# A change to a kernel

A Trainium2 kernel in raw Bass. Each change is traced through the code before it is run; then its result is given, and at the end why.

## The inputs

From the reference program:

~~~python
D_MODEL = 2048
BATCH = 1
SEQ = 256
DEPTH = 1
CHUNK = 64
SB_HEADS = 8
SB_HEAD_DIM = 128
SB_WIDTH = SB_HEADS * SB_HEAD_DIM
SB_QBLOCK = 128
HG_HEADS = 8
HG_KEY_DIM = 128
HG_VAL_DIM = 128
HG_WIDTH = HG_HEADS * HG_KEY_DIM
HG_VWIDTH = HG_HEADS * HG_VAL_DIM
RMS_EPS = 1e-6
PEER_HEADS = 8
PEER_HALF = 128
PEER_QDIM = 2 * PEER_HALF
N_KEYS = 128
N_EXPERTS = N_KEYS * N_KEYS
PEER_TOPK = 16
PEER_TOKBLOCK = 128
DEEPNORM_ALPHA = (2.0 * DEPTH) ** 0.25
DEEPNORM_BETA = (8.0 * DEPTH) ** -0.25
LN_EPS = 1e-5
IN_SIZES = (SB_WIDTH, SB_WIDTH, SB_WIDTH,
            HG_WIDTH, HG_WIDTH, HG_VWIDTH, HG_VWIDTH,
            D_MODEL, D_MODEL)
IN_OFFSETS = tuple(int(v) for v in np.cumsum(IN_SIZES)[:-1])
D_IN = int(sum(IN_SIZES))
kernel_name = "hybrid_sb_hgrn2_peer_deepnorm_block"
_drawn_inputs = setup_inputs
def setup_inputs(seed: int = 0) -> dict:
    key = jax.random.key(seed)
    ks = jax.random.split(key, 20)
    def nrm(k, shape, scale):
        return jax.random.normal(k, shape, jnp.float32) * scale
    L = DEPTH
    return {
        "x": nrm(ks[0], (BATCH, SEQ, D_MODEL), 1.0),
        "c": nrm(ks[1], (BATCH, D_MODEL), 1.0),
        "w_ada": nrm(ks[2], (L, D_MODEL, 6 * D_MODEL), 0.5 * D_MODEL ** -0.5),
        "b_ada": nrm(ks[3], (L, 6 * D_MODEL), 0.01),
        "w_in": nrm(ks[4], (L, D_MODEL, D_IN), D_MODEL ** -0.5),
        "hg_lb_logits": nrm(ks[5], (DEPTH + 1, HG_WIDTH), 0.1),
        "hg_norm_g": 1.0 + nrm(ks[6], (L, HG_VWIDTH), 0.02),
        "w_branch_a": nrm(ks[7], (L, SB_WIDTH, D_MODEL), SB_WIDTH ** -0.5),
        "w_branch_b": nrm(ks[8], (L, HG_VWIDTH, D_MODEL), HG_VWIDTH ** -0.5),
        "w_out": nrm(ks[9], (L, D_MODEL, D_MODEL), DEEPNORM_BETA * D_MODEL ** -0.5),
        "ln1_g": 1.0 + nrm(ks[10], (L, D_MODEL), 0.02),
        "ln1_b": nrm(ks[11], (L, D_MODEL), 0.02),
        "peer_wq": nrm(ks[12], (L, D_MODEL, PEER_HEADS * PEER_QDIM), D_MODEL ** -0.5),
        "peer_subkeys": nrm(ks[13], (L, PEER_HEADS, 2, N_KEYS, PEER_HALF), PEER_HALF ** -0.5),
        "peer_u": nrm(ks[14], (L, N_EXPERTS, D_MODEL), D_MODEL ** -0.5),
        "peer_v": nrm(ks[15], (L, N_EXPERTS, D_MODEL), DEEPNORM_BETA),
        "ln2_g": 1.0 + nrm(ks[16], (L, D_MODEL), 0.02),
        "ln2_b": nrm(ks[17], (L, D_MODEL), 0.02),
    }
def setup_inputs(seed=0):
    import zlib
    import numpy as np
    out = dict(_drawn_inputs(seed))
    spreads = {}
    factors = {'hg_norm_g': 3.181, 'ln2_g': 2.899, 'ln2_b': 2.826}
    for name, (base, spread) in spreads.items():
        noise = np.random.default_rng([zlib.crc32(name.encode()), seed]).standard_normal(out[name].shape)
        drawn = base * np.exp(spread * noise) if base else spread * noise
        out[name] = __import__('jax').numpy.asarray(drawn.astype(out[name].dtype))
    for name, factor in factors.items():
        out[name] = (out[name] * factor).astype(out[name].dtype)
    return out
~~~

## The kernel

This version passes the check below. Parts that the changes do not touch are left out, as marked.

~~~python
# ... lines 1 to 3 stand in the diff
import concourse.bass as bass
from concourse import mybir
F32 = mybir.dt.float32
U32 = mybir.dt.uint32
ALU = mybir.AluOpType
ACT = mybir.ActivationFunctionType
AX_X = mybir.AxisListType.X
ds = bass.ds
P = 128
TOKENS = 256
BLOCKS = TOKENS // P
D_MODEL = 2048
KT = D_MODEL // P
HEADS = 8
HEAD_DIM = 128
COLS = 256
PAIRS = HEADS * HEAD_DIM // COLS
CHUNK = KT * COLS
# ... lines 22 to 24 left out
TOPK = 16
SLOTS = HEADS * TOPK
N_KEYS = 128
U_RING, V_RING = 4, 6
DENSE = 32
FIRST_DENSE = N_KEYS - DENSE
GATHERED = FIRST_DENSE * N_KEYS
BATCH = 512 // DENSE
BATCHES = TOKENS // BATCH
MASKS = 8
QUADS = 4
# ... lines 36 to 44 left out
EARLY_STEPS = KT // 2
# ... lines 46 to 57 left out
C_BEFORE = C_LATER + P
C_LEVELS = C_BEFORE + 3 * P
# ... lines 60 to 69 left out
    before = c[:, C_BEFORE:C_LEVELS].reshape(P, 3, P)
# ... lines 71 to 84 left out
        self.engine, self.sem, self.base, self.n = engine, sem, 0, 0
    def step(self, instruction):
        instruction.then_inc(self.sem, 1)
        self.n += 1
    def settle(self):
        self.engine.wait_ge(*self.reached())
    def reached(self):
        return self.sem, self.base + self.n
    def link(self, instruction):
        self.step(instruction)
        self.settle()
    @contextmanager
    def loop(self, count, steps):
        before = self.base + self.n
        with self.engine.Fori(0, count) as i:
            self.base, self.n = i * steps + before, 0
            yield i
            assert self.n == steps, (self.n, steps)
        self.base, self.n = before + count * steps, 0
def block_kernel(nc, consts, x_rows, x_t, cond_cols, ada_early, ada_late, bias_cols, bias_late, w_early, weights, lb_logits, norm_gain,
                 ln_rows, subkeys_t, expert_u, expert_v, dense_u, x_mid, out):
    with ExitStack() as ctx:
        def sb(name, shape, dt=F32):
            return ctx.enter_context(nc.sbuf_tensor(name, shape, dt))
        def sem(name):
            return ctx.enter_context(nc.semaphore(name))
        from_one = []
        def sem1(name):
            from_one.append(sem(name))
            return from_one[-1]
        arena = sb("arena", [P, 7 * CHUNK])
# ... lines 116 to 120 left out
        h2_t = arena[:, 6 * CHUNK:7 * CHUNK].rearrange("p (k t) -> p k t", k=KT)
        ln1 = arena[:, 4 * CHUNK:5 * CHUNK].rearrange("p (a n) -> p a n", a=2)
        buf_a = sb("buf_a", [P, CHUNK])
        h_t = buf_a[:].rearrange("p (k t) -> p k t", k=KT)
        xr = buf_a[:].rearrange("p (b n) -> p b n", b=BLOCKS)
# ... lines 126 to 129 left out
        h2 = buf_b[:].rearrange("p (b n) -> p b n", b=BLOCKS)
# ... lines 131 to 135 left out
        row = D_MODEL
# ... lines 137 to 144 stand in the diff
        cst = sb("cst", [P, C_END])
        ident, ones = cst[:, C_IDENT:C_ONES], cst[:, C_ONES:C_LATER]
        later = cst[:, C_LATER:C_BEFORE]
        before = cst[:, C_BEFORE:C_LEVELS]
# ... lines 149 to 172 left out
        gates = mod_rows[:, spare:spare + BLOCKS * SLOTS].rearrange("p (b s) -> p b s", b=BLOCKS)
# ... lines 174 to 178 left out
        work = sb("work", [P, WORK])
        at = [0]
        def part(n):
            at[0] += n
            assert at[0] <= WORK, at[0]
            return work[:, at[0] - n:at[0]]
# ... lines 185 to 200 left out
        sk = part(2048).rearrange("p (c n) -> p c n", c=2 * HEADS)
        pq_t = [part(512) for _ in range(2)]
        out_term = pq_t[0].rearrange("p (b n) -> p b n", b=BLOCKS)
        rest = part(256).rearrange("p (c n) -> p c n", c=2)
        cand = part(256).rearrange("p (a c) -> p a c", a=TOPK)
# ... lines 206 to 212 stand in the diff
        pos = sb("pos", [P, TOPK], U32)
        hilo = sb("hilo", [P, 2, TOPK], U32)
        expert = sb("expert", [P, BLOCKS, SLOTS], U32)
        late = pq_t[0][:, 0:256].rearrange("p (c n) -> p c n", c=2)
        act, gel, wgt = part(TOPK), part(TOPK), part(TOPK)
        wgt_q = part(TOPK)
# ... lines 219 to 224 stand in the diff
        s_const, s_x, s_cols = sem("const_loaded"), sem("x_loaded"), sem("cols_loaded")
        s_bias = sem("late_bias_loaded")
        loaded = [sem(f"slot{s}_loaded") for s in range(4)]
        used = [sem1(f"slot{s}_used") for s in range(4)]
        ada_loaded = [sem(f"ada{s}_loaded") for s in range(2)]
        ada_used = [sem1(f"ada{s}_used") for s in range(2)]
        dve_step, act_step = sem("vector_steps"), sem("scalar_steps")
        early_loaded = [sem(f"early{s}_loaded") for s in range(2)]
        early_used = [sem1(f"early{s}_used") for s in range(2)]
# ... lines 234 to 240 left out
        s_hq, s_hv, s_eg, s_g, s_x3 = sem("hq_ready"), sem("hv_ready"), sem("g_exp"), sem1("g_ready"), sem("factors")
        s_lv, s_lvr, s_sc = sem("level_products"), sem("levels_read"), sem1("hgrn_scores")
        s_cr, s_crr, s_o, s_rs = sem("cross_products"), sem("cross_ready"), sem("o_products"), sem("rstd_ready")
        s_on, s_tr, s_bt = sem("o_normed"), sem("o_transposed"), sem1("hgrn_ready")
        s_ea, s_eb, s_a, s_am, s_bm = sem1("ga_exp"), sem1("gb_exp"), sem("branch_a"), sem1("a_merged"), sem1("b_merged")
        s_mm, s_row, s_mg = sem("mod_row_products"), sem1("mod_rows_ready"), sem1("merged_ready")
        s_xr, s_ln, s_sk = sem("x_rows_loaded"), [sem("ln1_loaded"), sem("ln2_loaded")], sem("subkeys_loaded")
        s_cen = sem("rows_read")
        s_x1, s_mid, s_xq = sem("x_mid_ready"), sem("x_mid_stored"), sem("x_quads_loaded")
# ... lines 250 to 263 stand in the diff
        v_used = [sem1(f"v{s}_used") for s in range(V_RING)]
        s_gel, s_wgt, s_out = sem("gelu_ready"), sem("spread_weights_ready"), sem("out_stored")
        block = ctx.enter_context(nc.Block())
        halves = [slice(0, D_MODEL // 2), slice(D_MODEL // 2, D_MODEL)]
        def wait_alone(engine, sem, value):
            engine.wait_ge(sem, value)
            engine.nop(nofuse=True)
        F_ATTN = (4, 4, 4, 4)
        F_HGRN = tuple(n + m * 2 for n, m in zip(F_ATTN, (1, 1, 1, 0)))
        F_GATE = tuple(n + PAIRS for n in F_HGRN)
# ... lines 274 to 294 stand in the diff
            sp.dma_start(cols[:, 128:160], bias_cols).then_inc(s_cols, 16)
            sp.dma_start(logits, lb_logits).then_inc(s_cols, 16)
            sp.dma_start(norm_col, norm_gain).then_inc(s_cols, 16)
            for g in range(EARLY_STEPS):
                for a in range(2):
                    n = 2 * g + a
                    s = n % 4
                    sp.wait_ge(used[s], 1 + n // 4)
                    sp.dma_start(arena[:, s * CHUNK:(s + 1) * CHUNK], ada_early[n * P:(n + 1) * P, :]).then_inc(loaded[s], 16)
# ... lines 304 to 350 left out
        def _(pool):
# ... lines 352 to 368 left out
            def gather_row(table, indices, n, e, slots, row_used, row_loaded):
                row = n * TOPK + e
# ... lines 371 to 373 left out
                pool.indirect_dma_start(slots[row % ring], None, table,
                                        bass.IndirectOffsetOnAxis(ap=indices[:, n // HEADS, column:column + 1], axis=0),
                                        bounds_check=GATHERED - 1, oob_is_err=False)\
                    .then_inc(row_loaded[row % ring], 16)
            def gather_u(n, e):
                gather_row(expert_u, expert, n, e, u_slot, u_used, u_loaded)
            def gather_v(n, e):
                gather_row(expert_v, expert_q, n, e, v_slot, v_used, v_loaded)
            for b in range(BLOCKS):
                pool.wait_ge(s_x1, b + 1)
                pool.dma_start(x_mid[b * P:(b + 1) * P, :], xr[:, b]).then_inc(s_mid, 16)
# ... lines 385 to 402 stand in the diff
        def _(act_e):
# ... lines 404 to 406 left out
            run(cond_sig, cond_in, ACT.Exp, scale=-1.0).then_inc(s_sig, 1)
            act_e.wait_ge(s_cond, 1)
            run(logits, logits, ACT.Exp).then_inc(s_sig, 1)
# ... lines 410 to 489 left out
            for b in range(BLOCKS):
                act_e.wait_ge(s_std, b + 1)
                me.link(run(ln_log[b], ln_mv[b][:, 0:1], ACT.Copy, scale=-1.0))
# ... lines 493 to 510 stand in the diff
            def rstd_of_groups(turn, first, last):
                act_e.wait_ge(s_spread, turn + 1)
# ... lines 513 to 520 stand in the diff
                run(row_t[:, t], ps[:, 6, 0:P], ACT.Copy)
                run(col_t[:, t], ps[:, 6, P:2 * P], ACT.Copy)
                run(minus_col_t[:, t], ps[:, 6, P:2 * P], ACT.Copy, scale=-1.0)
                run(gate_t[:, t], ps[:, 6, 2 * P:3 * P], ACT.Copy)
                run(minus_gate_t[:, t], ps[:, 6, 2 * P:3 * P], ACT.Copy, scale=-1.0).then_inc(s_slot, 1)
            def mask_cols(t):
                if t >= MASKS:
                    act_e.wait_ge(s_gmm, t - MASKS + 1)
                act_e.wait_ge(s_slot, t // P + 1)
# ... lines 530 to 557 stand in the diff
                rstd_of_groups(1 + g, QUADS + g, QUADS + g + 1)
        LEVEL_BANKS = (3, 5, 0, 3)
        @block.tensor
        def _(pe):
            mm = nc.tensor.matmul
            def project_t(bank, slot, rhs, tiles=KT, first=0, halves=range(2)):
                for c in halves:
                    for k in range(tiles):
                        last = mm(ps[:, bank, c * TOKENS:(c + 1) * TOKENS], ring[slot][:, first + k, c * P:(c + 1) * P],
                                  rhs[:, k, :], start=(k == 0), stop=(k == tiles - 1))
                return last
# ... lines 569 to 575 left out
            for g in range(EARLY_STEPS):
# ... lines 577 to 581 left out
                for k in range(2):
                    pe.wait_ge(s_h, 2 * g + k + 1)
                    for c in range(EARLY_TILES):
                        first, end = g == 0 and k == 0, g == EARLY_STEPS - 1 and k == 1
# ... lines 586 to 717 left out
            for i in range(2):
                for s in range(4):
# ... lines 720 to 722 left out
                    project_rows(s, s, merged_t).then_inc(used[s], 1)
                    if i == 0:
                        spread_mod_rows(((4, 5, 6), (7, 8), (9, 10), (11, 12))[s])
            for b in range(BLOCKS):
                pe.wait_ge(s_h2, b + 1)
                for g in range(4):
                    if b:
                        pe.wait_ge(s_h2t, (b - 1) * 4 + g + 1)
                    for k in range(4):
                        last = nc.tensor.transpose(ps[:, 4 + g, k * P:(k + 1) * P], h2[:, b, (4 * g + k) * P:(4 * g + k + 1) * P], ident)
# ... lines 733 to 751 stand in the diff
                pe.wait_ge(v_loaded[row % V_RING], 16 * (row // V_RING + 1))
                for j in range(QUADS):
                    last = mm(ps[j * GROUP:(j + 1) * GROUP, n // HEADS * QUADS + g, :], spread_w[n % 2][:, e, :],
                              v_slot[row % V_RING][:, j * QCOLS:(j + 1) * QCOLS],
                              start=n % HEADS == 0 and e % QUADS == 0, stop=False, skip_group_check=True)
                last.then_inc(v_used[row % V_RING], 1)
            def mean_of_quads(turn, groups, column, source, ready, done):
                pe.wait_ge(ready, turn + 1)
                for a in groups:
                    last = mm(ps[:, a, column:column + 1], mean_quads, source[:, a:a + 1], start=True, stop=True, skip_group_check=True)
                last.then_inc(done, 1)
            def means(turn, groups):
# ... lines 764 to 771 stand in the diff
                    pe.wait_ge(dense_loaded[a % 2], 16 * (a // 2 + 1))
                    if a > 1:
                        pe.wait_ge(s_dact, a - 1)
                tile = dense_slot[a % 2].rearrange("p (k j) -> p k j", k=KT)
                for k in range(4 * q, 4 * q + 4):
                    last = mm(ps[:, 4 + a % 2, 0:TOKENS], tile[:, k, :], h2_t[:, k, :], start=k == 0, stop=k == KT - 1)
                if q == 3:
                    last.then_inc(dense_used[a % 2], 1)
# ... lines 780 to 792 left out
            def transpose_choice(b):
# ... lines 794 to 797 left out
                nc.tensor.transpose(ps[:, 6, 2 * P:3 * P], gates[:, b, :], ident).then_inc(s_tok, 1)
            def spread_gates(t):
                i = t // BATCH
                if t % BATCH == 0:
                    pe.wait_ge(s_rowm, i + 1)
                    if i > 1:
                        pe.wait_ge(s_dw, i - 1)
                if t % 2 == 0:
                    pe.wait_ge(s_col, t // 2 + 1)
                else:
# ... lines 808 to 815 stand in the diff
                    pe.wait_ge(s_gt, BLOCKS * HEADS)
                    for b in range(BLOCKS):
                        transpose_choice(b)
# ... lines 819 to 825 stand in the diff
                    for t in TOKENS_AT.get((n, e), ()):
# ... lines 827 to 835 stand in the diff
                    if n == BLOCKS * HEADS and e >= QUADS and e % QUADS == 3:
# ... lines 837 to 840 left out
        def _(dve):
# ... lines 842 to 859 left out
            for g in range(EARLY_STEPS):
# ... lines 861 to 863 left out
                for a in range(2):
# ... lines 865 to 868 left out
                    for r in range(KT // 2):
                        factor = cond[:, a * KT // 2 + r:a * KT // 2 + r + 1]
                        if a == 0 and r == 0:
                            row = v.tensor_scalar(total, tile[:, r], factor, None, ALU.mult)
# ... lines 873 to 1042 left out
            for b in range(BLOCKS):
                dve.wait_ge(s_xn, b + 1)
                me.link(v.tensor_tensor(xr[:, b], xr[:, b], ln1[:, 0], ALU.mult))
                v.tensor_tensor(xr[:, b], xr[:, b], ln1[:, 1], ALU.add).then_inc(s_x1, 1)
# ... lines 1047 to 1052 left out
            def strike(values, indices, source, reduced):
                for j in range(len(source)):
# ... lines 1055 to 1083 stand in the diff
                wait_alone(dve, *me.reached())
                pairs, pairs_left = [cand.rearrange("p a c -> p (a c)")], [onehot[:, 0:256]]
                best8([best], pairs)
# ... lines 1087 to 1093 stand in the diff
                me.link(v.tensor_tensor(onehot.rearrange("p (k a) -> p k a", a=TOPK), spread(hilo_f, 2 * TOPK),
                                        iota.unsqueeze(1).to_broadcast([P, 2 * TOPK, TOPK]), ALU.is_equal))
                yield
                for c in range(2):
# ... lines 1098 to 1123 stand in the diff
                    for g in range(QUADS):
                        last = v.tensor_copy(target(k, g), source(k, g))
# ... lines 1126 to 1128 left out
            def experts_to_quads(b, heads):
                grouped = expert_q[:, b, :].rearrange("p (h g q) -> p h g q", h=HEADS, g=QUADS)
                by_slot = expert[:, b, :].rearrange("p (h k q) -> p h k q", h=HEADS, k=QUADS)
                to_quads(lambda k, g: grouped[k * GROUP:(k + 1) * GROUP, heads, g, :],
                         lambda k, g: by_slot[g * GROUP:(g + 1) * GROUP, heads, k, :]).then_inc(s_exq, 1)
            def weigh(n):
                dve.wait_ge(s_gel, n + 1)
                h = n % HEADS
                me.link(v.tensor_tensor(wgt, gel, gates_left[:, n // HEADS, h * TOPK:(h + 1) * TOPK], ALU.mult))
                me.link(to_quads(lambda k, g: wgt_q[k * GROUP:(k + 1) * GROUP, g * QUADS:(g + 1) * QUADS],
                                 lambda k, g: wgt[g * GROUP:(g + 1) * GROUP, k * QUADS:(k + 1) * QUADS]))
                if n > 1:
                    row = (n - 1) * TOPK - 1
                    dve.wait_ge(v_used[row % V_RING], 2 + row // V_RING)
                v.tensor_tensor(spread_w[n % 2], same_token.unsqueeze(1).to_broadcast([P, TOPK, GROUP]),
                                wgt_q.unsqueeze(2).to_broadcast([P, TOPK, GROUP]), ALU.mult).then_inc(s_wgt, 1)
                dve.wait_ge(s_wgt, n + 1)
            def add_to_rows(turn, groups):
                dve.wait_ge(s_xq, 16 * QUADS)
                dve.wait_ge(s_dv, 1)
                for a in groups:
                    b, g = a // QUADS, a % QUADS
                    row = (b * HEADS + HEADS - 1) * TOPK + (g + 1) * QUADS - 1
# ... lines 1152 to 1160 left out
            def squares_about_mean(turn, groups):
                own = slice(groups[0], groups[-1] + 1)
# ... lines 1163 to 1175 left out
            def block0_rows():
                yield from add_to_rows(0, range(QUADS))
# ... lines 1178 to 1204 stand in the diff
                    dve.wait_ge(s_gmm, (i - 1) * BATCH)
                v.tensor_tensor(row_mask[i % 2], keys[:, FIRST_DENSE:N_KEYS].unsqueeze(1).to_broadcast([P, BATCH, DENSE]),
                                row_t[:, i * BATCH:(i + 1) * BATCH].unsqueeze(2).to_broadcast([P, BATCH, DENSE]), ALU.is_equal).then_inc(s_rowm, 1)
            def mask_cols(t):
                if t >= MASKS:
                    dve.wait_ge(s_gmm, t - MASKS + 1)
# ... lines 1211 to 1270 stand in the diff
                squares_about_mean(1 + g, [QUADS + g])
# ... lines 1272 to 1321 left out
~~~

## The check

Each version is built for the chip and then run in the instruction-level simulator with its race detector on. The run must end, and the outputs must be finite and agree with the reference within bounds. A version can fail by a data race, a semaphore race, a deadlock, NaN or inf, wrong values, a read of memory that it has not written, or a refusal by the build. The simulator fills memory that was never written with NaN and refuses most reads of bytes that still belong to an earlier tile. The race detector takes semaphore waits and drains, with what follows from them, as order. Queue order serves between TensorE's matmuls and transposes, except in the row-tile case below; on another engine it does not order a compute instruction's write after an earlier compute instruction's read, whatever the distance. It also counts as data races, when nothing orders them, two engines on one PSUM bank and 32-partition quadrant, reads included; two matmuls from different row tiles of one tiling mode into one bank and quadrant; and two Pool instructions in which different Q7 cores both read or both write the same 16 partitions, the cores being counted from each operand's start partition. A wait on an engine's compute instruction covers its earlier compute instructions. Most reads of SBUF or PSUM bytes last written under another tensor's name are refused, padding included.

## Change 1, to the kernel above

~~~diff
--- before.py
+++ after.py
@@ -1,3 +1,4 @@
+import itertools
 import math
 from contextlib import ExitStack, contextmanager
 import numpy as np
@@ -137,8 +138,9 @@
         u_slot = [arena[:, s * row:(s + 1) * row] for s in (4, 5, 6, 7)]
         v_slot = [arena[:, s * row:(s + 1) * row] for s in (8, 9, 10, 11)] + [shift2, scale2]
         dense_slot = [arena[:, s * row:(s + 1) * row] for s in (2, 3)]
-        dense_act = [buf_a[:].rearrange("p (a t) -> p a t", t=TOKENS), arena[:, 0:CHUNK].rearrange("p (a t) -> p a t", t=TOKENS)]
+        dense_act = [arena[:, 0:CHUNK].rearrange("p (a t) -> p a t", t=TOKENS), buf_a[:].rearrange("p (a t) -> p a t", t=TOKENS)]
         late_scores = gate1.rearrange("p (c n) -> p c n", c=2 * HEADS)
+        kept_scores = [xr[:, 0].rearrange("p (c n) -> p c n", c=2 * HEADS), late_scores]
         col_mask = gate1[:, 0:MASKS * N_KEYS].rearrange("p (r n) -> p r n", r=MASKS)
         row_mask = [gate1[:, MASKS * N_KEYS + n * 512:MASKS * N_KEYS + (n + 1) * 512].rearrange("p (t a) -> p t a", t=BATCH) for n in range(2)]
         ln2q = gate1[:, 0:2 * QCOLS].rearrange("p (a c) -> p a c", a=2)
@@ -206,7 +208,7 @@
         onehot = part(512)
         top_v = part(32).rearrange("p (c k) -> p c k", c=2)
         top_if = part(32).rearrange("p (c k) -> p c k", c=2)
-        best, soft = part(TOPK), part(TOPK)
+        best = part(TOPK)
         hilo_f, expert_f = part(32), part(32)
         soft_sum = part(1)
         top_i = sb("top_i", [P, 2, TOPK], U32)
@@ -219,6 +221,7 @@
         gates_left = part(BLOCKS * SLOTS).rearrange("p (b s) -> p b s", b=BLOCKS)
         col_t = part(TOKENS)
         distance = [pq_t[1][:, n * N_KEYS:(n + 1) * N_KEYS] for n in range(2)]
+        raw_act = [pq_t[0][:, n * TOKENS:(n + 1) * TOKENS] for n in range(2)]
         products = [xr[:, 1], sk.rearrange("p c n -> p (c n)")]
         expert_q = sb("expert_q", [P, BLOCKS, SLOTS], U32)
         ps = ctx.enter_context(nc.psum_tensor("ps", [P, 8, 512], F32))
@@ -250,14 +253,14 @@
         s_mean, s_avg, s_dev, s_spread = sem("quad_means"), sem("row_means"), sem("quad_variances"), sem("row_variances")
         s_y, s_var, s_std, s_xn, s_fin = sem1("out_added"), sem("ln_var"), sem("ln_rstd"), sem("x_normed"), sem("rows_final")
         s_h2, s_h2p, s_h2t = sem("h2_ready"), sem("h2_transposed"), sem("h2t_ready")
-        s_pq, s_ks, s_top, s_late = sem("pq_ready"), sem("key_scores"), sem1("scores_read"), sem1("late_scores_kept")
+        s_pq, s_ks, s_kept = sem("pq_ready"), sem("key_scores"), sem("scores_kept")
         s_sd, s_se, s_ex, s_gt = sem("soft_in"), sem("soft_exp"), sem("experts_ready"), sem("gates_ready")
         s_exq = sem("experts_in_quads")
         dense_loaded = [sem(f"dense{s}_loaded") for s in range(2)]
         dense_used = [sem1(f"dense{s}_used") for s in range(2)]
         s_dact, s_tok, s_slot = sem("dense_act_ready"), sem("choice_transposed"), sem("choice_by_slot")
         s_col, s_colv, s_rowm, s_gmm, s_dw = sem("col_masks_act"), sem("col_masks_dve"), sem("row_masks"), sem("gate_products"), sem("dense_weights")
-        s_dv = sem("dense_v_added")
+        s_dv, s_raw = sem("dense_v_added"), sem1("raw_act_used")
         u_loaded = [sem(f"u{s}_loaded") for s in range(U_RING)]
         u_used = [sem1(f"u{s}_used") for s in range(U_RING)]
         v_loaded = [sem(f"v{s}_loaded") for s in range(V_RING)]
@@ -274,21 +277,38 @@
         F_OUT = tuple(n + m * GATES for n, m in zip(F_GATE, (1, 1, 1, 0)))
         F_QUERY = tuple(n + 2 for n in F_OUT)
         F_END = tuple(n + m * 4 for n, m in zip(F_QUERY, (1, 1, 0, 0)))
-        EARLY_DENSE = 4
-        FIRST_MASKS = 6
-        late_steps = [(n, e) for n in range(1, 6) for e in range(1, TOPK, 2)]
-        dense_steps = [(n, e) for n in range(1, 6) for e in range(TOPK)]
+        FIRST_MASKS = 5
+        FIRST_BESIDE = 7
+        choice_steps = [(n, e) for n in range(0, 5) for e in range(TOPK) if e % 4 < 3]
+        dense_steps = [(n, e) for n in range(1, HEADS + 1) for e in range(TOPK)][FIRST_BESIDE + 1:-4]
         mask_steps = [(n, e) for n in range(FIRST_MASKS, HEADS + 1) for e in range(TOPK)]
-        v_steps = [(n, e) for n in range(HEADS + 2, 2 * HEADS - 1) for e in range(TOPK)]
-        def shares(steps, first, last):
-            count = last - first
-            return {step: range(first + i * count // len(steps), first + (i + 1) * count // len(steps)) for i, step in enumerate(steps)}
-        DENSE_U_AT = shares(dense_steps, 4 * EARLY_DENSE, 4 * DENSE)
-        DENSE_V_AT = shares(v_steps, 0, 4 * DENSE)
-        TOKENS_AT = {(FIRST_MASKS + t * 3 // BATCH // TOPK, t * 3 // BATCH % TOPK): [] for t in range(TOKENS)}
-        for t in range(TOKENS):
-            TOKENS_AT[FIRST_MASKS + t * 3 // BATCH // TOPK, t * 3 // BATCH % TOPK].append(t)
-        SOFT_AT = {late_steps[5 * h + 3]: [h] for h in range(HEADS)}
+        v_steps = [(n, e) for n in range(HEADS + 2, HEADS + 6) for e in range(TOPK)]
+        def shares(steps, count):
+            return {step: range(i * count // len(steps), (i + 1) * count // len(steps)) for i, step in enumerate(steps)}
+        DENSE_U_AT = shares(dense_steps, 4 * DENSE)
+        DENSE_V_AT = shares(v_steps, 4 * DENSE)
+        TOKENS_AT = shares(mask_steps, TOKENS)
+        SOFT_AT = {choice_steps[4 * k - 2]: k for k in range(6, BLOCKS * HEADS)}
+        ACT_DELAY, MIX_DELAY = 2, 6
+        row_order = [(n, e) for n in range(BLOCKS * HEADS) for e in range(TOPK)]
+        GELU_AT, MIXED_AT, DONE_TOKENS = {}, {}, {}
+        for step, pieces in DENSE_U_AT.items():
+            for i in pieces:
+                if i % 4 == 3:
+                    GELU_AT.setdefault(row_order[min(row_order.index(step) + ACT_DELAY, row_order.index((HEADS, TOPK - 1)))], []).append(i // 4)
+        mixed = done = 0
+        WEIGH_AT, DONE_TILES = {}, {}
+        for step in row_order[:row_order.index((HEADS, TOPK - 1)) + 1]:
+            if step in mask_steps and mask_steps.index(step) >= MIX_DELAY and mask_steps.index(step) % 4 == MIX_DELAY % 4:
+                WEIGH_AT[step] = mixed
+                DONE_TILES[mixed] = done
+                mixed += 1
+            for a in GELU_AT.get(step, ()):
+                MIXED_AT.setdefault(step, []).append(a)
+                DONE_TOKENS[a] = mixed * BATCH
+                done += 1
+        DONE_TILES[mixed] = done
+        assert done == DENSE and mixed == BATCHES - 1, (done, mixed)
         @block.sync
         def _(sp):
             sp.dma_start(cols[:, 0:16], cond_cols).then_inc(s_cols, 16)
@@ -385,18 +405,19 @@
             wait_alone(pool, s_ex, 1)
             for e in range(TOPK):
                 gather_u(0, e)
-                if e == U_RING:
-                    wait_alone(pool, s_exq, 1)
-                if e >= U_RING and e % 2:
-                    gather_v(0, (e - U_RING) // 2)
+            wait_alone(pool, s_exq, 1)
+            for e in range(V_RING):
+                gather_v(0, e)
             for n in range(1, BLOCKS * HEADS):
                 wait_alone(pool, s_ex, n + 1)
                 for e in range(TOPK):
                     gather_u(n, e)
-                    if e == 0 and n in (2, HEADS + 1):
-                        wait_alone(pool, s_exq, 2 + n // HEADS)
-                    if n > 1 or e >= (TOPK - U_RING) // 2:
+                    if e == 0 and n in (2, 5, HEADS + 1):
+                        wait_alone(pool, s_exq, (2, 5, HEADS + 1).index(n) + 2)
+                    if n > 1:
                         gather_v(n - 1, e)
+                    elif e + V_RING < TOPK:
+                        gather_v(0, e + V_RING)
             for e in range(TOPK):
                 gather_v(BLOCKS * HEADS - 1, e)
         @block.scalar
@@ -493,18 +514,10 @@
                 me.link(run(ln_log[b], ln_log[b], ACT.Copy, scale=ln_rstd[b]))
                 act_e.wait_ge(s_cen, b + 1)
                 run(xr[:, b], xr[:, b], ACT.Identity, bias=ln_log[b], scale=ln_rstd[b]).then_inc(s_xn, 1)
-            with me.loop(2, 0) as i:
-                for s in range(4):
-                    act_e.wait_ge(used[s % 2], i * 2 + (1 + F_QUERY[s % 2] + s // 2 + 1))
-                    run(pq_t[s % 2], ps[:, s % 2, :], ACT.Copy).then_inc(s_pq, 1)
-                    act_e.wait_ge(s_ks, i * 4 + (s + 1))
-                    run(late_scores[:, ds((i * 4 + s) * 2, 2), :], ps[:, 4 + s % 2, 0:256].rearrange("p (c n) -> p c n", c=2), ACT.Copy)\
-                        .then_inc(s_late, 1)
-                    act_e.wait_ge(s_sd, i * 4 + (s + 1))
-                    run(soft, soft, ACT.Exp).then_inc(s_se, 1)
-            def soft_exp(n):
-                act_e.wait_ge(s_sd, n)
-                run(soft, soft, ACT.Exp).then_inc(s_se, 1)
+            def soft_exp(k):
+                own = gates[:, k // HEADS, k % HEADS * TOPK:(k % HEADS + 1) * TOPK]
+                act_e.wait_ge(s_sd, k + 1)
+                run(own, own, ACT.Exp).then_inc(s_se, 1)
             def gelu(n):
                 act_e.wait_ge(u_used[U_RING - 1], n * (TOPK // U_RING) + (1 + TOPK // U_RING))
                 run(gel, act, ACT.Gelu).then_inc(s_gel, 1)
@@ -513,8 +526,20 @@
                 me.link(run(q_log[:, first:last], ps[:, first:last, 1], ACT.Ln, bias=ln_eps))
                 run(q_rstd[:, first:last], q_log[:, first:last], ACT.Exp, scale=-0.5).then_inc(s_std, 1)
             def dense_gelu(a):
+                done = DONE_TOKENS[a]
                 act_e.wait_ge(dense_used[a % 2], 2 + a // 2)
-                run(dense_act[a // 16][:, a % 16, :], ps[:, 4 + a % 2, 0:TOKENS], ACT.Gelu).then_inc(s_dact, 1)
+                if a == 16:
+                    act_e.wait_ge(s_ex, HEADS)
+                    act_e.wait_ge(u_used[U_RING - 1], 1 + 3 * TOPK // U_RING)
+                if done < TOKENS:
+                    last = run(dense_act[a // 16][:, a % 16, done:TOKENS], ps[:, 4 + a % 2, done:TOKENS], ACT.Gelu)
+                if done:
+                    if done < TOKENS:
+                        me.step(last)
+                    earlier = sum(DONE_TOKENS[x] > 0 for x in range(a - 1))
+                    act_e.wait_ge(s_raw, 1 + earlier)
+                    last = run(raw_act[a % 2][:, 0:done], ps[:, 4 + a % 2, 0:done], ACT.Gelu)
+                last.then_inc(s_dact, 1)
             def choice_by_slot(b):
                 t = slice(b * P, (b + 1) * P)
                 act_e.wait_ge(s_tok, b + 1)
@@ -530,28 +555,38 @@
                 me.link(run(distance[t // 2 % 2], keys, ACT.Abs, bias=minus_col_t[:, t:t + 1]))
                 run(col_mask[:, t % MASKS], distance[t // 2 % 2], ACT.Relu, bias=gate_t[:, t:t + 1], scale=minus_gate_t[:, t:t + 1])\
                     .then_inc(s_col, 1)
-            for n in range(BLOCKS * HEADS):
+            act_e.wait_ge(s_mid, 16 * BLOCKS)
+            for h in range(HEADS):
+                s = h % 2
+                act_e.wait_ge(used[s], 1 + F_QUERY[s] + h // 2 + 1)
+                run(pq_t[s], ps[:, 6 + s, :], ACT.Copy).then_inc(s_pq, 1)
+                act_e.wait_ge(s_ks, h + 1)
+                for b in range(BLOCKS):
+                    last = run(kept_scores[b][:, 2 * h:2 * h + 2, :],
+                               ps[:, 4 + b, s * 2 * N_KEYS:(s + 1) * 2 * N_KEYS].rearrange("p (c n) -> p c n", c=2), ACT.Copy)
+                last.then_inc(s_kept, 1)
+                for k in ([0], [], [1], [2], [], [3], [4], [5])[h]:
+                    soft_exp(k)
+                if h == 4:
+                    gelu(0)
+            for n in range(1, BLOCKS * HEADS):
                 for e in range(TOPK):
-                    for h in SOFT_AT.get((n, e), ()):
+                    if (n, e) in SOFT_AT:
                         nc.scalar.preload_act_table_set("natural_log_exp_and_others")
-                        soft_exp(HEADS + h + 1)
+                        soft_exp(SOFT_AT[n, e])
                         nc.scalar.preload_act_table_set("gelu_and_others")
                     if n == FIRST_MASKS and e == 0:
                         for b in range(BLOCKS):
                             choice_by_slot(b)
-                    for a in DENSE_U_AT.get((n, e), ()):
-                        if a % 4 == 3:
-                            dense_gelu(a // 4)
+                    for a in GELU_AT.get((n, e), ()):
+                        dense_gelu(a)
                     for t in TOKENS_AT.get((n, e), ()):
                         if t % 2 == 0:
                             mask_cols(t)
-                    if n == BLOCKS * HEADS - 1 and e == 13:
+                    if n == BLOCKS * HEADS - 1 and e == 6:
                         nc.scalar.preload_act_table_set("natural_log_exp_and_others")
                         rstd_of_groups(0, 0, QUADS)
                         nc.scalar.preload_act_table_set("gelu_and_others")
-                if n == 0:
-                    for a in range(EARLY_DENSE):
-                        dense_gelu(a)
                 gelu(n)
             nc.scalar.preload_act_table_set("natural_log_exp_and_others")
             for g in range(QUADS):
@@ -733,19 +768,6 @@
                     last.then_inc(s_h2p, 1)
             pe.wait_ge(s_h2t, 4 * BLOCKS)
             pe.wait_ge(s_sk, 16)
-            with pe.Fori(0, 2) as i:
-                for s in range(4):
-                    pe.wait_ge(loaded[s % 2], i * 32 + (F_QUERY[s % 2] + s // 2 + 1) * 16)
-                    project_t(s % 2, s % 2, h2_t).then_inc(used[s % 2], 1)
-                    pe.wait_ge(s_pq, i * 4 + (s + 1))
-                    pe.wait_ge(s_top, i * 4 + (1 + max(s - 1, 0)))
-                    pe.wait_ge(s_late, i * 4 + (1 + max(s - 1, 0)))
-                    for b in range(BLOCKS):
-                        for c in range(2):
-                            last = mm(ps[:, 2 + 2 * b + s % 2, c * P:(c + 1) * P],
-                                      pq_t[s % 2][:, c * TOKENS + b * P:c * TOKENS + (b + 1) * P],
-                                      sk[:, ds((i * 4 + s) * 2 + c, 1), :].rearrange("p a n -> p (a n)"), start=True, stop=True)
-                    last.then_inc(s_ks, 1)
             def weigh_row(n, e):
                 row = n * TOPK + e
                 g = e // QUADS
@@ -764,8 +786,6 @@
                 mean_of_quads(turn, groups, 0, q_mv[:, :, 0], s_mean, s_avg)
             def variances(turn, groups):
                 mean_of_quads(turn, groups, 1, q_dev, s_dev, s_spread)
-            pe.wait_ge(s_top, 1 + HEADS)
-            pe.wait_ge(s_late, 1 + HEADS)
             def dense_u_piece(i):
                 a, q = i // 4, i % 4
                 if q == 0:
@@ -808,8 +828,26 @@
                     pe.wait_ge(s_colv, t // 2 + 1)
                 mm(ps[:, 6 + i % 2, t % BATCH * DENSE:(t % BATCH + 1) * DENSE], col_mask[:, t % MASKS], row_mask[i % 2][:, t % BATCH, :],
                    start=True, stop=True, skip_group_check=True).then_inc(s_gmm, 1)
-            for i in range(4 * EARLY_DENSE):
-                dense_u_piece(i)
+            for h in range(HEADS):
+                s = h % 2
+                pe.wait_ge(loaded[s], (F_QUERY[s] + h // 2 + 1) * 16)
+                project_t(6 + s, s, h2_t).then_inc(used[s], 1)
+                pe.wait_ge(s_pq, h + 1)
+                if h > 1:
+                    pe.wait_ge(s_kept, h - 1)
+                for b in range(BLOCKS):
+                    for c in range(2):
+                        last = mm(ps[:, 4 + b, (2 * s + c) * N_KEYS:(2 * s + c + 1) * N_KEYS],
+                                  pq_t[s][:, c * TOKENS + b * P:c * TOKENS + (b + 1) * P], sk[:, 2 * h + c, :], start=True, stop=True)
+                last.then_inc(s_ks, 1)
+                if h == 5:
+                    pe.wait_ge(s_wgt, 1)
+                    for e in range(0, 3):
+                        weigh_row(0, e)
+                if h == 6:
+                    for e in range(3, FIRST_BESIDE):
+                        weigh_row(0, e)
+            pe.wait_ge(s_kept, HEADS)
             for n in range(1, BLOCKS * HEADS + 1):
                 pe.wait_ge(s_wgt, n)
                 if n == FIRST_MASKS:
@@ -819,7 +857,7 @@
                     pe.wait_ge(s_slot, BLOCKS)
                 if n == HEADS + 1:
                     pe.wait_ge(s_dw, BATCHES)
-                for e in range(TOPK):
+                for e in range(FIRST_BESIDE if n == 1 else 0, TOPK):
                     weigh_row(n - 1, e)
                     for i in DENSE_U_AT.get((n, e), ()):
                         dense_u_piece(i)
@@ -827,9 +865,9 @@
                         spread_gates(t)
                     for i in DENSE_V_AT.get((n, e), ()):
                         dense_v_piece(i)
-                    if n == BLOCKS * HEADS - 1 and e == 6:
+                    if n == BLOCKS * HEADS - 2 and e == 13:
                         means(0, range(QUADS))
-                    if n == BLOCKS * HEADS - 1 and e == 12:
+                    if n == BLOCKS * HEADS - 1 and e == 4:
                         variances(0, range(QUADS))
                     if n == BLOCKS * HEADS and e >= QUADS and e % QUADS == 1:
                         means(e // QUADS, [QUADS + e // QUADS - 1])
@@ -1055,29 +1093,22 @@
                     me.step(v.max_index(indices[j][:, 0:8], values[j][:, 0:8], source[j]))
                     me.step(v.match_replace(reduced[j], values[j][:, 0:8], source[j], LOWEST))
                 wait_alone(dve, *me.reached())
-            def next8(values, indices, reduced, scores_read=None):
+            def next8(values, indices, reduced):
                 for value, left in zip(values, reduced):
                     me.step(v.max(value[:, 8:16], left))
                 wait_alone(dve, *me.reached())
                 for j in range(len(reduced)):
-                    last = v.max_index(indices[j][:, 8:16], values[j][:, 8:16], reduced[j])
-                    if j < len(reduced) - 1 or scores_read is None:
-                        me.step(last)
-                if scores_read is None:
-                    me.settle()
-                else:
-                    last.then_inc(scores_read[0], 1)
-                    me.settle()
-                    dve.wait_ge(*scores_read)
-            def choice(b, h, source, scores_ready=None, scores_read=None):
-                n = b * HEADS + h
-                if scores_ready is not None:
-                    wait_alone(dve, *scores_ready)
+                    me.step(v.max_index(indices[j][:, 8:16], values[j][:, 8:16], reduced[j]))
+                me.settle()
+            def choice(k):
+                b, h = k // HEADS, k % HEADS
+                own = slice(h * TOPK, (h + 1) * TOPK)
+                wait_alone(dve, s_kept, h + 1)
                 values, indices = [top_v[:, c] for c in range(2)], [top_i[:, c] for c in range(2)]
-                left = [rest[:, c] for c in range(2)]
+                source, left = [kept_scores[b][:, 2 * h + c, :] for c in range(2)], [rest[:, c] for c in range(2)]
                 best8(values, source)
                 strike(values, indices, source, left)
-                next8(values, indices, left, scores_read)
+                next8(values, indices, left)
                 yield
                 me.step(v.tensor_copy(top_if, top_i[:]))
                 me.step(v.tensor_tensor(cand, spread(top_v[:, 0], TOPK), top_v[:, 1].unsqueeze(1).to_broadcast([P, TOPK, TOPK]), ALU.add))
@@ -1087,7 +1118,7 @@
                 strike([best], [pos[:]], pairs, pairs_left)
                 yield
                 next8([best], [pos[:]], pairs_left)
-                v.tensor_scalar(soft, best, best[:, 0:1], None, ALU.subtract).then_inc(s_sd, 1)
+                v.tensor_scalar(gates[:, b, own], best, best[:, 0:1], None, ALU.subtract).then_inc(s_sd, 1)
                 me.step(v.tensor_scalar(hilo[:, 0], pos[:], 4, None, ALU.logical_shift_right))
                 me.link(v.tensor_scalar(hilo[:, 1], pos[:], 15, None, ALU.bitwise_and))
                 me.link(v.tensor_copy(hilo_f, hilo[:].rearrange("p c k -> p (c k)")))
@@ -1098,26 +1129,29 @@
                     half = onehot[:, c * 256:(c + 1) * 256].rearrange("p (k a) -> p k a", a=TOPK)
                     me.step(v.tensor_tensor(half, half, top_if[:, c].unsqueeze(1).to_broadcast([P, TOPK, TOPK]), ALU.mult))
                 me.settle()
-                own = slice(h * TOPK, (h + 1) * TOPK)
                 me.link(v.tensor_reduce(halves_of[:, :, b, own], onehot.rearrange("p (c k a) -> p c k a", c=2, a=TOPK), AX_X, ALU.add))
                 me.link(v.scalar_tensor_tensor(out=expert_f[:, 0:TOPK], in0=halves_of[:, 0, b, own], scalar=float(N_KEYS),
                                                in1=halves_of[:, 1, b, own], op0=ALU.mult, op1=ALU.add))
-                v.tensor_copy(expert[:, b, h * TOPK:(h + 1) * TOPK], expert_f[:, 0:TOPK]).then_inc(s_ex, 1)
-                yield
-                dve.wait_ge(s_se, n + 1)
-                me.link(v.tensor_reduce(soft_sum, soft, AX_X, ALU.add))
+                v.tensor_copy(expert[:, b, own], expert_f[:, 0:TOPK]).then_inc(s_ex, 1)
+            def normed_gates(k):
+                b, h = k // HEADS, k % HEADS
+                own = slice(h * TOPK, (h + 1) * TOPK)
+                dve.wait_ge(s_se, k + 1)
+                me.link(v.tensor_reduce(soft_sum, gates[:, b, own], AX_X, ALU.add))
                 me.link(v.reciprocal(soft_sum, soft_sum))
-                v.tensor_scalar(gates[:, b, h * TOPK:(h + 1) * TOPK], soft, soft_sum, None, ALU.mult).then_inc(s_gt, 1)
-                dve.wait_ge(s_gt, n + 1)
+                v.tensor_scalar(gates[:, b, own], gates[:, b, own], soft_sum, None, ALU.mult).then_inc(s_gt, 1)
+                dve.wait_ge(s_gt, k + 1)
                 me.link(v.scalar_tensor_tensor(out=gates_left[:, b, own], in0=halves_of[:, 0, b, own], scalar=float(FIRST_DENSE),
                                                in1=gates[:, b, own], op0=ALU.is_lt, op1=ALU.mult))
             def reduce_row(n, e):
                 row = n * TOPK + e
                 s = row % U_RING
+                if n == 3 and e == 0:
+                    dve.wait_ge(s_kept, HEADS)
                 if row:
                     dve.wait_ge(u_used[(row - 1) % U_RING], 2 + (row - 1) // U_RING)
                 dve.wait_ge(u_loaded[s], 16 * (row // U_RING + 1))
-                v.tensor_tensor_reduce(out=products[n > 0], in0=u_slot[s], in1=h2[:, n // HEADS], scale=1.0, scalar=0.0,
+                v.tensor_tensor_reduce(out=products[n > 2], in0=u_slot[s], in1=h2[:, n // HEADS], scale=1.0, scalar=0.0,
                                        op0=ALU.mult, op1=ALU.add, accum_out=act[:, e:e + 1]).then_inc(u_used[s], 1)
             def to_quads(target, source):
                 for k in range(QUADS):
@@ -1178,27 +1212,21 @@
                 for _ in range(4):
                     yield
                 squares_about_mean(0, range(QUADS))
-                for _ in range(5):
+                for _ in range(4):
                     yield
                 for g in range(QUADS):
                     finish_group(0, g)
                     yield
-            ROWS_IN_QUERY = (0, 2, 2, 2, 2, 2, 3, 3)
-            row = 0
-            for h in range(HEADS):
-                for _ in choice(0, h, [ps[:, 2 + h % 2, c * P:(c + 1) * P] for c in range(2)], (s_ks, h + 1), (s_top, h + 2)):
-                    pass
-                if h == 0:
-                    dve.wait_ge(s_ex, 1)
-                    experts_to_quads(0, slice(0, 1))
-                if h == 1:
-                    dve.wait_ge(s_mid, 16 * BLOCKS)
-                for _ in range(ROWS_IN_QUERY[h]):
-                    reduce_row(0, row)
-                    row += 1
-            dve.wait_ge(s_ex, HEADS)
-            experts_to_quads(0, slice(1, HEADS))
-            weigh(0)
+            def choices():
+                for k in range(BLOCKS * HEADS):
+                    for piece, _ in enumerate(itertools.chain(choice(k), [None])):
+                        if piece == 1 and k:
+                            normed_gates(k - 1)
+                        if piece == 3 and k in QUADS_AFTER:
+                            dve.wait_ge(s_ex, k + 1)
+                            experts_to_quads(*QUADS_AFTER[k])
+                        yield
+                normed_gates(BLOCKS * HEADS - 1)
             def mask_rows(i):
                 dve.wait_ge(s_slot, BLOCKS)
                 if i > 1:
@@ -1211,60 +1239,60 @@
                 dve.wait_ge(s_slot, t // P + 1)
                 v.tensor_scalar(col_mask[:, t % MASKS], keys, col_t[:, t:t + 1], gate_t[:, t:t + 1], ALU.is_equal, ALU.mult).then_inc(s_colv, 1)
             def weigh_dense(i):
-                dve.wait_ge(s_dact, DENSE)
+                done = DONE_TILES[i]
+                dve.wait_ge(s_dact, done)
                 dve.wait_ge(s_gmm, (i + 1) * BATCH)
                 spread_gates = ps[:, 6 + i % 2, :].rearrange("p (t a) -> p a t", t=BATCH)
-                for r in range(DENSE // 16):
-                    own = dense_act[r][:, :, i * BATCH:(i + 1) * BATCH]
-                    last = v.tensor_tensor(own, own, spread_gates[:, r * 16:(r + 1) * 16, :], ALU.mult)
-                    if r < DENSE // 16 - 1:
+                parts = [(r, 16 * r, min(16 * r + 16, done)) for r in range(2) if done > 16 * r]
+                parts += [(r, max(16 * r, done), 16 * r + 16) for r in range(2) if done < 16 * r + 16]
+                for r, first, end in parts:
+                    own = dense_act[r][:, first - 16 * r:end - 16 * r, i * BATCH:(i + 1) * BATCH]
+                    if end <= done:
+                        last = v.tensor_tensor(own, own, spread_gates[:, first:end, :], ALU.mult)
+                    else:
+                        last = v.tensor_copy(own, spread_gates[:, first:end, :])
+                    if (r, first, end) != parts[-1]:
                         me.step(last)
                 last.then_inc(s_dw, 1)
-            def late_choices():
-                before = None
-                for h in range(HEADS):
-                    pieces = choice(1, h, [late_scores[:, h * 2 + c, :] for c in range(2)])
-                    for _ in range(2):
-                        next(pieces)
-                        if before is not None:
-                            next(before, None)
-                            before = None
-                        yield
-                    for _ in range(2):
-                        next(pieces)
-                        yield
-                    yield
-                    before = pieces
-                next(before, None)
-            late = late_choices()
+            def mix(a):
+                done = DONE_TOKENS[a]
+                if done:
+                    own = dense_act[a // 16][:, a % 16, 0:done]
+                    dve.wait_ge(s_dact, a + 1)
+                    dve.wait_ge(s_dw, done // BATCH)
+                    v.tensor_tensor(own, own, raw_act[a % 2][:, 0:done], ALU.mult).then_inc(s_raw, 1)
+            QUADS_AFTER = {0: (0, slice(0, 1)), 3: (0, slice(1, 4)), HEADS - 1: (0, slice(4, HEADS)), 2 * HEADS - 1: (1, slice(0, HEADS))}
+            picks = choices()
+            for _ in range(4):
+                next(picks)
+            dve.wait_ge(s_mid, 16 * BLOCKS)
             block0 = block0_rows()
-            for n in range(1, BLOCKS * HEADS):
+            for n in range(BLOCKS * HEADS):
                 for e in range(TOPK):
                     reduce_row(n, e)
-                    if (n, e) in late_steps:
-                        next(late, None)
+                    if (n, e) in choice_steps:
+                        next(picks, None)
                     if (n, e) in mask_steps:
                         step = mask_steps.index((n, e))
-                        if step % 3 == 0:
-                            mask_rows(step // 3)
-                        for t in TOKENS_AT.get((n, e), ()):
+                        if step % 4 == 0:
+                            mask_rows(step // 4)
+                        for t in TOKENS_AT[n, e]:
                             if t % 2:
                                 mask_cols(t)
-                        if step >= 5 and step % 3 == 2:
-                            weigh_dense(step // 3 - 1)
-                    if n == BLOCKS * HEADS - 1:
+                    if (n, e) in WEIGH_AT:
+                        weigh_dense(WEIGH_AT[n, e])
+                    for a in MIXED_AT.get((n, e), ()):
+                        mix(a)
+                    if (n, e) >= (BLOCKS * HEADS - 2, 4) and e % 2 == 0:
                         next(block0, None)
-                if n == 5:
-                    for _ in late:
+                if n == FIRST_MASKS - 1:
+                    for _ in picks:
                         pass
-                    dve.wait_ge(s_ex, BLOCKS * HEADS)
-                    experts_to_quads(1, slice(0, HEADS))
                 if n == HEADS:
                     weigh_dense(BATCHES - 1)
-                if n == BLOCKS * HEADS - 1:
-                    for _ in block0:
-                        pass
                 weigh(n)
+            for _ in block0:
+                pass
             for g in range(QUADS):
                 for _ in add_to_rows(1 + g, [QUADS + g]):
                     pass
~~~

### Trace

1. Hunks in diff order.
   - `itertools` import.
   - `dense_act` halves swapped: tiles 0-15 in arena 0:4096, 16-31 in `buf_a`. `kept_scores` = `xr[:, 0]` and `gate1`.
   - `soft` dropped. `raw_act` = halves of `pq_t[0]`.
   - Semaphores `s_top`, `s_late` go; `s_kept`, `s_raw` (from one) come.
   - Schedule tables: dense pieces, masks, V pieces, soft exps, gelus, mixes.
   - Pool: all u rows of head 0, then six v rows; `s_exq` waits at n = 2, 5, 9.
   - ACT: unrolled query loop, split `dense_gelu`.
   - PE: projections in banks 6/7, scores in 4/5, rows (0,0..6) inside the loop.
   - DVE: choices from SBUF, `normed_gates`, partial `weigh_dense`, `mix`, earlier `block0`.

2. Query banks. Head h projects into bank `6 + s`. Its previous reader is the ACT copy of head h-2, and PE passed `s_pq >= h-1` in that trip. Scores of head h go to banks 4 and 5, columns by s. Can ACT still be reading head h-1 there, since PE waits only `s_kept >= h-1`? PE also waits `s_pq >= h+1`, and that ACT copy follows both kept copies of h-1 in ACT's order, so the wait covers them. No collision. For `pq_t[s]`, ACT waited `s_ks >= h-1` in trip h-2 before overwriting it at h.

3. Start flags. The Trainium skill's PSUM page says `first_mm` clears bits over the whole bank and written quadrants. Score matmuls are single, and each projection half completes before the next starts. Rows (0,0..6) accumulate in banks 0 and 1, which the projections never touch. The n=1 loop resumes at e=7 with starts at 8 and 12.

4. Piece count in `choice(k)`: three yields plus the chained `None` give four pieces; `s_sd` lies in piece 2 and `s_ex` in piece 3. Four initial `next` calls plus 5*12 = 60 steps make 64 = 16*4. `choice_steps[4*k-2]` is exactly the step of `s_sd` for k. k=6 gives index 22, (1,13); k=15 gives index 58, (4,13). The last `normed_gates(15)` runs in `for _ in picks` after n=4.

5. Does the unrolled query loop deadlock? In n=0 DVE runs k=1..3, needing `s_kept` up to 4 and soft exps 0, 1, 2, which ACT issues at h=0, 2, 3. ACT then waits at h=4 in `gelu(0)` for `u_used[3] >= 5`, meaning rows 0..15, and these need nothing later from ACT. `weigh(0)` follows, and PE at h=5 waits `s_wgt >= 1` after issuing `s_ks` 6. ACT h=6 waits for `s_sd` 5, DVE step 14 = (1,2); its u row follows `gather_v(0,7)`, needing weigh_row(0,1), done at h=5. ACT h=7 waits `s_sd` 6 at (1,8); its row follows `gather_v(0,13)`, needing weigh_row(0,7), behind PE's `s_kept >= 8`. That increment precedes `soft_exp(5)`. PE's row (0,6) at h=6 needs only weigh_row(0,0). The cycle does not close.

6. Pool's `s_exq`: increments come after k=0, 3, 7, 15. n=2 waits 2 (heads 1-3), n=5 waits 3 (heads 4-7), n=9 waits 4. k=7 ends at step 27, in n=2; k=15 ends in n=4. All are available in time. Indices for head n need k=n, at step 4n-1, before row (n,0).

7. Overlays. `xr[:, 0]` is written by ACT after `s_mid >= 32` and after h2 (PE waited `s_h2`). `xr[:, 1]` is the product buffer for n<=2, after DVE's `s_mid`. `sk` becomes the product buffer at n=3 after `s_kept >= 8`, past PE's last reads. `buf_a` tile 16 waits `s_ex >= 8` and `u_used[3] >= 13`: row 47 is the twelfth on slot 3, plus the initial one. Arena 0:4096 is ring slot 0, last read at h=6, and `dense_used` follows. `gate1` masks need `s_slot`, downstream of `s_gt >= 16`, after all choices.

8. Gates in place: DVE writes and signals `s_sd`; ACT exponentiates after it; DVE reads after `s_se`. The `best` read by that subtraction precedes linked `hilo` work, whose wait covers it before the next choice rewrites `best`. `gates_left` of head n exists before `weigh(n)`.

9. Dense timetable: 128 pieces over 128-8-4 = 116 steps, the last at (8,11), gelu 31 at (8,13). Masks: 64 steps of 4 tokens, so batch i covers steps 4i..4i+3. `WEIGH_AT` is 6, 10, ..., 62: 15 entries, matching the assert. Batch 0 at step 6 needs `s_gmm` 16, reached by PE at step 3. Batch i+2 at step 4i+8 needs `s_dw >= i+1`, issued at 4i+6. Column masks wait on PE two steps back; PE's v rows then need only older u rows.

10. Are values lost where a tile's gelu comes after some gates? In one step order is weigh, then tiles, both in the tables and in DVE. `weigh_dense(i)` multiplies tiles below `DONE_TILES[i]` and copies gates into the others; such a later tile has `DONE_TOKENS[a] >= 16(i+1)`. ACT writes only tokens from `done` on directly and puts the rest in `raw_act`; `mix` multiplies them after `s_dact >= a+1` and `s_dw >= done//16`. The token sets are disjoint and complete. The largest done is at most 240, so both gelu branches define `last`.

11. `raw_act[a % 2]` reuse: `earlier` counts mixes of tiles 0..a-2 and `s_raw` starts at one, so tile a waits for `mix(a-2)`. Its PSUM bank is released by `s_dact` on the second gelu, which covers the first. PE's `s_dw >= 16` at n=9 comes from `weigh_dense(15)`, which DVE issues after every mix; that covers gelu reads of banks 4/5 and gate reads of 6/7 before block 1 rows use them.

12. Tail: nexts fall at (14,4), (14,6), ... The body of `add_to_rows` is partly omitted. With a yield between groups, squares run at (15,2) after means at (14,13); PE variances at (15,4), ACT rstd at (15,6), finishing from (15,10). V pieces end at (13,15), before `s_dv` is needed. SP's destinations and waits are also left out, and those could matter for the swapped buffers, but no printed line conflicts.

13. No fault follows. The riskiest new access is the `mix` read and write across `raw_act` and `dense_act`, closed by `dve.wait_ge(s_dw, done // BATCH)` and `act_e.wait_ge(s_raw, 1 + earlier)`. The forecast is a pass, with residual doubt in the omitted SP and tail lines.

Verdict before the run: it passes the check (chance of passing: 77 in 100).

### Result

The version passed the check. It also gave the right result on a Trainium2 chip.

## Why change 1 passed

A near version failed with a data race:

~~~text
RaceCondition: Single-core race (core 0)
WRITE(work) without proper synchronization with prior op READ(work) which is PE instruction #2439, but this WRITE is only synchronized with PE instructions through #2404.
Prior Instruction I-5796 :  PE Matmult out=[dt.float32@ps_set+2816:[[4096, 128], [1, 128]]] in=[dt.float32@work_set+1280:[[4864, 128], [1, 128]], dt.float32@work_set+2688:[[4864, 128], [1, 128]]] start_tensor_calc=True stop_tensor_calc=True tile_size=(128, 128) tile_position=(0, 0) 
[cut]
~~~

From that version to this one:

~~~diff
--- before.py
+++ after.py
@@ -531,4 +531,5 @@
                 if a == 16:
                     act_e.wait_ge(s_ex, HEADS)
+                    act_e.wait_ge(u_used[U_RING - 1], 1 + 3 * TOPK // U_RING)
                 if done < TOKENS:
                     last = run(dense_act[a // 16][:, a % 16, done:TOKENS], ps[:, 4 + a % 2, done:TOKENS], ACT.Gelu)
@@ -1146,8 +1147,10 @@
                 row = n * TOPK + e
                 s = row % U_RING
+                if n == 3 and e == 0:
+                    dve.wait_ge(s_kept, HEADS)
                 if row:
                     dve.wait_ge(u_used[(row - 1) % U_RING], 2 + (row - 1) // U_RING)
                 dve.wait_ge(u_loaded[s], 16 * (row // U_RING + 1))
-                v.tensor_tensor_reduce(out=products[n > 0], in0=u_slot[s], in1=h2[:, n // HEADS], scale=1.0, scalar=0.0,
+                v.tensor_tensor_reduce(out=products[n > 2], in0=u_slot[s], in1=h2[:, n // HEADS], scale=1.0, scalar=0.0,
                                        op0=ALU.mult, op1=ALU.add, accum_out=act[:, e:e + 1]).then_inc(u_used[s], 1)
             def to_quads(target, source):
~~~

The change runs the query heads beside the expert rows, and `sk`, read by PE for all eight heads, is also a product buffer of `reduce_row`. The line that keeps it safe is `products[n > 2]`, which holds the products off `sk` until n = 3. The added `dve.wait_ge(s_kept, HEADS)` states the order there, although DVE has by then already waited for the eighth `s_kept` in `choice(7)`, at step (2,0). The eighth `s_kept` follows the eighth `s_ks`, so every read of `sk` is over.

The near version used `products[n > 0]` with no such wait. Its message fits head 5, b = 1, c = 0: with `sk` at offset 0 of `work`, 1280 = 10*128 and 2688 = 2560 + 128; `ps` offset 2816 is bank 5, column 256. The order reached is instruction 2404, and 2404 + 32 projection matmuls + 3 score matmuls = 2439. That bound is head 4's last score matmul, which ACT waits for before `gelu(0)`, and `weigh(0)` waits for that. The writer is likely the product write of row (1,0), since the message does not name it.

Keeping `xr[:, 1]` through n = 2 also needs those rows to be done before the dense tiles in that half of `buf_a` are written. ACT's new `u_used[U_RING - 1]` wait, value 13, says so, but by the printed tables tile 16's gelu comes at (5,7), after `gelu(2)`, which waits for the same value. Without that wait: not run.

Before the change, DVE took all eight heads' scores after `s_ks` before any n = 1 row. The deciding rule, an overwrite must be ordered after the earlier read, is in the message.

The trace in hindsight. Step 7 decided it: it moves the products to `sk` only at n = 3 after `s_kept >= 8`, "past PE's last reads", and counts row 47 as the twelfth on slot 3, giving 13. Step 13 named the `mix` accesses as riskiest; their waits hold, but the near version's fault was in the overlay of step 7. Step 12 rested in part on left-out lines of `add_to_rows` and the SP queue. The passing run settles those doubts for the simulator, and the right result on the chip does so for that run.

To carry over. When a change overlaps two phases that used to run one after the other, list each buffer that the later phase reuses as scratch, and find for its first overwrite a wait that follows the earlier phase's last read on the other engine.
